# A change to a kernel

A Trainium2 kernel in raw Bass. Each change is traced through the code before it is run; then its result is given, and at the end why.

## The inputs

From the reference program:

~~~python
D_MODEL = 1024
BATCH = 1
SEQ = 512
DEPTH = 1
DEC_BATCH = 8
DEC_SEQ = 8
PAST_LEN = 4096
PAGE_SIZE = 128
D_INNER = 2 * D_MODEL
SSD_HEAD_DIM = 64
SSD_HEADS = D_INNER // SSD_HEAD_DIM
SSD_GROUPS = 4
HEADS_PER_GROUP = SSD_HEADS // SSD_GROUPS
D_STATE = 128
D_CONV = 4
CONV_DIM = D_INNER + 2 * SSD_GROUPS * D_STATE
SSD_CHUNK = 128
MLA_HEADS = 8
Q_LORA = D_MODEL // 4
KV_LORA = D_MODEL // 4
QK_NOPE = 128
ROPE_DIM = 64
V_HEAD = 128
ROPE_THETA = 10000.0
ATTN_SCALE = (QK_NOPE + ROPE_DIM) ** -0.5
Q_BLOCK = 128
N_EXPERTS = 32
TOP_K = 4
D_FF = D_MODEL
SWIGLU_ALPHA = 1.702
SWIGLU_LIMIT = 7.0
MOE_BLOCK = 128
DN_ALPHA = (2 * DEPTH) ** 0.25
DN_BETA = (8 * DEPTH) ** -0.25
LN_EPS = 1e-5
RMS_EPS = 1e-6
IN_SIZES = (Q_LORA, KV_LORA, ROPE_DIM, D_INNER, CONV_DIM, SSD_HEADS, D_MODEL, D_MODEL)
IN_SPLITS = tuple(int(s) for s in np.cumsum(IN_SIZES)[:-1])
D_IN_TOTAL = int(sum(IN_SIZES))
kernel_name = 'hybrid_ssd_mla_moe_deepnorm_step'
~~~

The reference program's inputs, by name, type and shape:

~~~text
x_prompt: float32 [1, 512, 1024]
x_sample: float32 [8, 8, 1024]
cache_kv_latent: float32 [1, 320, 128, 256]
cache_k_rope: float32 [1, 320, 128, 64]
state_ssm: float32 [1, 8, 32, 64, 128]
state_conv: float32 [1, 8, 3, 3072]
page_table: int32 [8, 32]
w_in: float32 [1, 1024, 7776]
ssd_conv_w: float32 [1, 4, 3072]
ssd_conv_b: float32 [1, 3072]
ssd_dt_bias: float32 [1, 32]
ssd_a_log: float32 [1, 32]
ssd_d: float32 [1, 32]
ssd_norm_g: float32 [1, 2048]
mla_q_norm_g: float32 [1, 256]
w_q_b: float32 [1, 256, 1536]
mla_kv_norm_g: float32 [1, 256]
w_kv_b: float32 [1, 256, 2048]
w_branch_a: float32 [1, 2048, 1024]
w_branch_b: float32 [1, 1024, 1024]
w_out: float32 [1, 1024, 1024]
ln1_g: float32 [1, 1024]
ln1_b: float32 [1, 1024]
router_w: float32 [1, 1024, 32]
router_b: float32 [1, 32]
exp_w_gu: float32 [1, 32, 1024, 2048]
exp_b_gu: float32 [1, 32, 2048]
exp_w_down: float32 [1, 32, 1024, 1024]
exp_b_down: float32 [1, 32, 1024]
ln2_g: float32 [1, 1024]
ln2_b: float32 [1, 1024]
~~~

## The kernel

This version passes the check below. Parts that the changes do not touch are left out, as marked.

~~~python
import math
from contextlib import ExitStack, contextmanager
import numpy as np
import concourse.bass as bass
from concourse import mybir
F32 = mybir.dt.float32
F32R = mybir.dt.float32r
I32 = mybir.dt.int32
U32 = mybir.dt.uint32
ALU = mybir.AluOpType
ACT = mybir.ActivationFunctionType
AX = mybir.AxisListType.X
# ... lines 13 to 15 left out
NSEQ, TS = 8, 8
NS = NSEQ * TS
# ... lines 18 to 24 left out
HEADS, NOPE, ROPE, VH = 8, 128, 64, 128
# ... lines 26 to 43 left out
ATT_SCALE = (NOPE + ROPE) ** -0.5
# ... lines 45 to 47 left out
MASKED = -1e30
# ... lines 49 to 58 left out
K_ONE = K_STRICT + P
K_CAUS = K_ONE + P
K_BTRI = K_CAUS + P
K_BALL = K_BTRI + NS
K_BEND = K_BALL + NS
K_BROW = K_BEND + NSEQ
K_BCOL = K_BROW + NSEQ
K_NEW = K_BCOL + NSEQ * NS
K_PAIR = K_NEW + 2 * NS - TS
# ... lines 68 to 75 left out
K_SUB = K_FOLD + HEADS * TS
K_BMOD = K_SUB + 1
K_W = K_BMOD + 4
def constants():
# ... lines 80 to 88 left out
    same = l[:, None] // TS == l[None, :] // TS
# ... lines 90 to 92 left out
    c[:NS, K_BEND:K_BEND + NSEQ] = l[:, None] == s[None, :] * TS + TS - 1
    c[:NS, K_BROW:K_BROW + NSEQ] = l[:, None] // TS == s[None, :]
    c[:, K_BCOL:K_BCOL + NSEQ * NS] = (s[:, None] == l[None, :] // TS).reshape(1, -1)
    t = np.arange(TS)
    c[:, K_NEW:K_PAIR] = MASKED
    c[:HEADS * TS, K_NEW + NS - TS:K_NEW + NS] = np.where(t[None, :] <= np.tile(t, HEADS)[:, None], 0, MASKED)
    c[:, K_FOLD:K_FOLD + HEADS * TS] = r % (HEADS * TS) == np.arange(HEADS * TS)[None, :]
    c[:, K_SUB] = np.arange(P) % 16
    c[:NS, K_BMOD:K_BMOD + 4] = l[:, None] // TS % 4 == np.arange(4)[None, :]
# ... lines 102 to 114 left out
def rope_tables():
    half = ROPE // 2
    inv = np.float32(10000.0) ** (-np.arange(half, dtype=np.float32) / np.float32(half))
    pos = np.concatenate([np.arange(SEQ), np.tile(PAST + np.arange(TS), NSEQ)]).astype(np.float32)
    ang = np.zeros((NT * P, half), np.float32)
    ang[:T] = pos[:, None] * inv[None, :]
    both = np.stack([np.cos(ang), np.sin(ang)]).astype(np.float32)
# ... lines 122 to 133 left out
def stage_latents(nc, io, sb):
# ... lines 135 to 137 left out
    with ExitStack() as ctx:
# ... lines 139 to 152 left out
        banks = ctx.enter_context(nc.psum_tensor("banks", [P, 8, 512], F32))
# ... lines 154 to 161 left out
        K = sb.const
        w_view = io.w_in.rearrange("(k p) n -> p k n", p=P)
        with nc.Block() as block:
            @block.sync
            def _(sp):
# ... lines 167 to 181 left out
                sp.dma_start(gq[:], io.gq.broadcast_to((P, QL))).then_inc(g_in, 16)
                sp.dma_start(gkv, io.gkv.broadcast_to((P, KVL))).then_inc(g_in, 16)
# ... lines 184 to 186 left out
                with nc.allow_non_contiguous_dma(reason="a table of pages"):
                    for j in range(8):
                        sp.dma_start(page[16 * j:16 * (j + 1)], by_page[j:j + 1].broadcast_to((16, NSEQ, 4))).then_inc(page_in, 16)
# ... lines 190 to 319 left out
AHEAD_ROWS = 6
TURNED = 8
BLK = 8
NJ = (KVL + ROPE) // 32
NQ = HEADS * TS
# ... lines 325 to 347 left out
def stage_prompt_attention(nc, io, sb):
    with ExitStack() as ctx:
# ... lines 350 to 364 left out
        neg = buf("neg", [P, 2])
        den = buf("den", [P, 2])
        banks = ctx.enter_context(nc.psum_tensor("banks2", [P, 8, 512], F32))
        K = sb.const
# ... lines 369 to 379 left out
        with nc.Block() as block:
# ... lines 381 to 500 left out
            def _(act):
# ... lines 502 to 526 left out
                for i in range(n_steps + 2):
# ... lines 528 to 535 left out
                    if i < n_steps:
# ... lines 537 to 541 left out
                        act.activation(prob[:, i % 2, 0:n], banks[:, 2 + i % 2, 0:n], ACT.Exp, bias=neg[:, i % 2:i % 2 + 1],
                                       scale=ATT_SCALE, accum_out=den[:, i % 2:i % 2 + 1]).then_inc(expd, 1)
# ... lines 544 to 546 left out
            def _(dve):
                half = ROPE // 2
                for i in range(NT):
# ... lines 550 to 552 left out
                    c = sb.rope[0:n, 0, i, :].unsqueeze(1).broadcast_to((n, HEADS, half))
                    s = sb.rope[0:n, 1, i, :].unsqueeze(1).broadcast_to((n, HEADS, half))
# ... lines 555 to 581 left out
                for i in range(n_steps + 3):
                    if i < n_steps:
# ... lines 584 to 588 left out
                        dve.reduce_max(mx[:, i % 2:i % 2 + 1], banks[:, 2 + i % 2, 0:(q + 1) * P], AX).then_inc(vec, 1)
# ... lines 590 to 592 left out
                        dve.tensor_scalar(neg[:, i % 2:i % 2 + 1], mx[:, i % 2:i % 2 + 1], -ATT_SCALE, None, ALU.mult).then_inc(maxed, 1)
# ... lines 594 to 607 left out
def stage_sample_attention(nc, io, sb):
# ... lines 609 to 612 left out
    PARTS = ((0, 4), (4, 8), (8, NJ))
    with ExitStack() as ctx:
# ... lines 615 to 626 left out
        def landed_by(u):
            s = u % RING
            first = 0 if s < AHEAD_ROWS else 16 if s < TURNED else 32
            return first + 32 * (u // RING)
# ... lines 631 to 635 left out
        prob_new = kept_x(sb)[0:NQ, X_UNITS:].rearrange("p (b n) -> p b n", b=NSEQ)
        top_new = buf("top_new", [NQ, NSEQ])
        mx = buf("mx3", [P, 2])
        neg = buf("neg3", [P, NSEQ, 2])
# ... lines 640 to 645 left out
        probT_new = spare[:, 4096:4096 + 2 * NQ].rearrange("p (a n) -> p a n", a=2)
        c_new = spare[:, KD * T - KVL:KD * T]
        small = spare[:, 4096 + 2 * NQ:KD * T - KVL]
        new = small[0:NQ, 0:NSEQ * TS].rearrange("p (b t) -> p b t", b=NSEQ)
        top, share, share2 = (small[:, NSEQ * (TS + 2 * j):NSEQ * (TS + 2 * j + 2)].rearrange("p (b a) -> p b a", b=NSEQ) for j in range(3))
        moved = prob[0:NQ].rearrange("p (b r) -> p b r", b=NSEQ)
        banks = ctx.enter_context(nc.psum_tensor("banks3", [P, 8, 512], F32))
        K = sb.const
        unit_in = [sem(f"unit_in{i}") for i in range(RING)]
        q_in = [sem("q_in0"), sem("q_in1")]
        keyed, scored = [sem(f"keyed{i}") for i in range(3)], [sem(f"scored{i}") for i in range(3)]
        p_ready, p_out = sem("p_ready"), sem("p_out")
        zeroed, fresh_ready, fresh_put, fresh_expd, fresh_turned, fresh_out = (sem(n) for n in (
            "zeroed3", "fresh_ready", "fresh_put", "fresh_expd", "fresh_turned", "fresh_out"))
        maxed, negd, expd, pv_done, pv_out = (sem(n) for n in ("maxed", "negd", "expd", "pv_done", "pv_out"))
        summed, merged, shifted, weighed, o_turned, ol_out = (sem(n) for n in (
            "summed", "merged", "shifted", "weighed", "o_turned", "ol_out"))
        o_kept, x_in, o_in, val_in = sem("o_kept"), sem("x_in"), sem("o_in"), sem("val_in")
        kept_o = sb.oT[:, :, 0:SEQ]
        with nc.Block() as block:
            @block.sync
            def _(sp):
                sp.dma_start(io.o_rows[:, HEADS - 1], sb.oT[:, HEADS - 1, 0:SEQ]).then_inc(o_kept, 16)
                for b in range(2, NSEQ):
                    sp.wait_ge(scored[2], b - 1)
                    load_queries(sp, io, sb, b, q_in[b % 2])
                sp.wait_ge(pv_done, 5 * 5 + 5)
                sp.dma_start(kept_o, io.o_rows).then_inc(o_in, 16)
                sp.wait_ge(pv_done, 5 * 6 + 2)
                sp.dma_start(kept_x(sb)[:, 0:X_UNITS], io.x_rows[:, 0:X_UNITS]).then_inc(x_in, 16)
                sp.wait_ge(fresh_turned, NSEQ)
                sp.dma_start(kept_x(sb)[:, X_UNITS:], io.x_rows[:, X_UNITS:]).then_inc(x_in, 16)
                sp.wait_ge(pv_done, 5 * 7 + 2)
                w_val = io.wkv.rearrange("(k p) (h d) -> p k h d", p=P, h=HEADS)
                for r in range(2):
                    sp.dma_start(sb.wkv[:, r].rearrange("p (h d) -> p h d", h=HEADS)[:, :, NOPE:], w_val[:, r, :, NOPE:]).then_inc(val_in, 16)
                sp.wait_ge(val_in, 32)
                sp.wait_ge(o_in, 16)
                sp.wait_ge(x_in, 32)
            @block.gpsimd
            def _(pool):
                def more_rows(u):
                    load_rows(pool, io, sb, u, rows_of(u), unit_in[u % RING])
                def more_rots(u):
                    load_rots(pool, io, sb, u, rots_of(u), unit_in[u % RING])
                for u in range(AHEAD_ROWS, TURNED):
                    more_rows(u)
                pool.memset(prob_new, 0.0)
                pool.memset(probT_new[NS:P], 0.0)
                pool.memset(c_new[NS:P], 0.0)
                pool.memset(new_sum[NQ:P], 0.0)
                pool.memset(neg[NQ:P, :, 0], -MASKED).then_inc(zeroed, 1)
                pool.wait_ge(scored[0], 1)
                more_rows(8)
                pool.wait_ge(keyed[2], 1)
                more_rots(8)
                pool.wait_ge(scored[1], 1)
                more_rows(9)
                more_rots(9)
                pool.wait_ge(scored[2], 1)
                pool.wait_ge(o_kept, 16)
                more_rows(10)
                pool.wait_ge(p_ready, 1)
                more_rows(11)
                pool.wait_ge(p_ready, 2)
                more_rots(10)
                more_rots(11)
                for s in range(3, NSEQ):
                    b, u = s - 3, 4 * s
                    pool.wait_ge(keyed[2], b + 2)
                    pool.wait_ge(scored[0], b + 2)
                    more_rots(u)
                    pool.wait_ge(p_ready, 4 * b + 4)
                    more_rots(u + 1)
                    pool.wait_ge(scored[1], b + 2)
                    more_rots(u + 2)
                    pool.wait_ge(scored[2], b + 2)
                    more_rots(u + 3)
                    pool.wait_ge(pv_done, 5 * b + 2)
                    more_rows(u)
                    pool.wait_ge(pv_done, 5 * b + 3)
                    more_rows(u + 1)
                    pool.wait_ge(pv_done, 5 * b + 4)
                    more_rows(u + 2)
                    pool.wait_ge(p_ready, 4 * (b + 1) + 2)
# ... lines 731 to 738 stand in the diff
                        mm = pe.matmul(o, sb.qrS[0:ROPE, b].rearrange("p h t -> p (h t)"), sb.krT[:, at], start=False, stop=True)
                    mm.then_inc(fresh_ready, 1)
                def turn(b, g):
                    pe.wait_ge(expd, 2 * b + g // 2 + 1)
                    if 4 * b + g >= 2:
                        pe.wait_ge(p_out, 4 * b + g - 1)
                    for k in range(4):
                        at = (4 * g + k) * P
                        mm = pe.transpose(banks[:, 4 + g % 2, k * P:(k + 1) * P], prob[:, at:at + P], K[:, K_ID:K_ID + P])
# ... lines 748 to 754 stand in the diff
                    first, end = PARTS[part]
                    if part == 0:
                        if b >= 1:
                            pe.wait_ge(expd, 2 * b)
                        if b >= 2:
                            pe.wait_ge(q_in[b % 2], 64 * (b // 2))
                    pe.wait_ge(keyed[part], b + 1)
                    for j in range(first, end):
                        for c in range(2):
                            for i in range(4):
                                at = slice(32 * i, 32 * (i + 1))
                                mm = pe.matmul(banks[64 * c:64 * (c + 1), i, :], q4[at, b % 2, j, :], keyT[at, j, c * 2 * HALF:(c + 1) * 2 * HALF],
                                               start=(j == 0), stop=(j == NJ - 1))
                    mm.then_inc(scored[part], 1)
                def values(b):
                    if b >= 1:
                        pe.wait_ge(pv_out, b)
                    for m in range(M):
                        e, k = divmod(m, BLK)
                        if m % 4 == 0:
                            pe.wait_ge(p_out, 4 * b + m // 4 + 1)
                        for c in range(2):
                            mm = pe.matmul(banks[64 * c:64 * (c + 1), 6, 0:KVL], probT[:, m, 64 * c:64 * (c + 1)], rows_of(4 * b + 2 * e + c)[:, k, :],
                                           start=(m == 0), stop=(m == M - 1 and c == 1))
                        if m % 4 == 3:
# ... lines 780 to 787 stand in the diff
                    if b < NSEQ:
                        scores(b, 0)
                    if b >= 1:
                        turn(b - 1, 2)
                        turn(b - 1, 3)
                        turn_fresh(b - 1)
                    if b < NSEQ:
                        scores(b, 1)
                        scores(b, 2)
                    if b >= 1:
                        values(b - 1)
                for b in range(NSEQ):
                    pe.wait_ge(weighed, b + 1)
                    for r in range(2):
                        mm = pe.transpose(banks[:, r, b * NQ:(b + 1) * NQ], o_rows[0:NQ, b, r * P:(r + 1) * P], K[0:NQ, K_ID:K_ID + NQ])
                mm.then_inc(o_turned, 1)
            @block.scalar
            def _(act):
                def copies(b):
                    if b >= 1:
                        act.wait_ge(pv_done, 5 * b)
                    for g in range(4):
                        act.wait_ge(p_ready, 4 * b + g + 1)
                        act.activation(probT[:, 4 * g:4 * g + 4, :], banks[:, 4 + g % 2, :].rearrange("p (k n) -> p k n", k=4),
                                       ACT.Copy).then_inc(p_out, 1)
                    act.wait_ge(zeroed, 1)
                    act.wait_ge(fresh_turned, b + 1)
                    act.activation(probT_new[0:NS, b % 2, :], banks[0:NS, 7, 0:NQ], ACT.Copy).then_inc(fresh_out, 1)
                def exponents(b):
                    act.wait_ge(negd, b + 1)
                    for e in range(2):
                        act.activation(prob[:, e * BLK * P:(e + 1) * BLK * P].rearrange("p (k i x) -> p i k x", k=BLK, i=4),
                                       banks[:, 0:4, e * HALF:(e + 1) * HALF].rearrange("p i (k x) -> p i k x", k=BLK),
                                       ACT.Exp, bias=neg[:, b, 1:2], scale=ATT_SCALE, accum_out=part_sum[:, b, e:e + 1]).then_inc(expd, 1)
                    act.activation(prob_new[:, b, TS * b:TS * (b + 1)], new[:, b, :], ACT.Exp, bias=neg[0:NQ, b, 1:2], scale=ATT_SCALE,
                                   accum_out=new_sum[0:NQ, b:b + 1]).then_inc(fresh_expd, 1)
                for b in range(NSEQ + 1):
                    if b >= 1:
                        copies(b - 1)
                    if b < NSEQ:
                        exponents(b)
                act.wait_ge(merged, 3)
                act.activation(share, share, ACT.Exp).then_inc(merged, 1)
                act.wait_ge(merged, 8)
                for b in range(NSEQ):
                    if b == NSEQ - 1:
                        act.wait_ge(pv_out, NSEQ)
                    act.activation(moved[:, b, :], o_rows[NQ:P, b, :], ACT.Copy, scale=share2[NQ:P, b, 0:1]).then_inc(shifted, 1)
                act.wait_ge(o_turned, 1)
                act.activation(sb.olS[:, 1].rearrange("p h (b t) -> p b h t", b=NSEQ),
                               banks[:, 1, :].rearrange("p (b h t) -> p b h t", b=NSEQ, h=HEADS), ACT.Copy).then_inc(ol_out, 1)
            @block.vector
            def _(dve):
                def turn_keys(b, part):
                    first, end = PARTS[part]
                    if b >= 1:
                        dve.wait_ge(scored[part], b)
                    for w in range(4):
                        u, (e, c) = 4 * b + w, divmod(w, 2)
                        if u >= AHEAD_ROWS:
                            dve.wait_ge(unit_in[u % RING], landed_by(u))
                        src = rots_of(u) if part == 2 else rows_of(u)[:, :, 32 * first:32 * end]
                        at = (2 * c + e) * HALF
                        ins = dve.transpose(keyT[:, first:end, at:at + HALF].rearrange("p j (k x) -> p j k x", k=BLK),
                                            src.rearrange("p k (j x) -> p j k x", x=32))
                    ins.then_inc(keyed[part], 1)
                def highest(b):
                    dve.wait_ge(scored[2], b + 1)
                    if b >= 2:
                        dve.wait_ge(negd, b - 1)
                    dve.reduce_max(mx[:, b % 2:b % 2 + 1], banks[:, 0:4, :], mybir.AxisListType.XY).then_inc(maxed, 1)
                    dve.wait_ge(maxed, b + 1)
                    dve.scalar_tensor_tensor(out=neg[:, b, 1:2], in0=mx[:, b % 2:b % 2 + 1], scalar=-ATT_SCALE,
                                             in1=neg[:, b, 0:1], op0=ALU.mult, op1=ALU.min).then_inc(negd, 1)
                def gather(b):
                    dve.wait_ge(pv_done, 5 * b + 5)
# ... lines 864 to 878 stand in the diff
                    if b + 1 < NSEQ:
                        turn_keys(b + 1, 0)
# ... lines 881 to 886 stand in the diff
                dve.wait_ge(fresh_expd, NSEQ)
                dve.wait_ge(negd, NSEQ)
                dve.tensor_copy(stat[:, :, 0], neg[:, :, 1])
                dve.tensor_tensor(whole[:], part_sum[:, :, 0], part_sum[:, :, 1], ALU.add).then_inc(summed, 1)
                dve.wait_ge(summed, 1)
                dve.tensor_tensor(stat[:, :, 1], whole[:], new_sum[:], ALU.add).then_inc(summed, 1)
                dve.wait_ge(summed, 2)
                for q in range(4):
                    ins = dve.tensor_copy(other[32 * ((q + 2) % 4):32 * ((q + 2) % 4) + 32], stat[32 * q:32 * q + 32])
                ins.then_inc(merged, 1)
                dve.wait_ge(merged, 1)
                dve.tensor_tensor(top[:, :, 0:1], stat[:, :, 0:1], other[:, :, 0:1], ALU.min).then_inc(merged, 1)
                dve.wait_ge(merged, 2)
                dve.tensor_tensor(share[:, :, 0:1], top[:, :, 0:1], stat[:, :, 0:1], ALU.subtract)
                dve.tensor_tensor(share[:, :, 1:2], top[:, :, 0:1], other[:, :, 0:1], ALU.subtract).then_inc(merged, 1)
                dve.wait_ge(merged, 4)
                dve.tensor_tensor(share2[:, :, 0:1], share[:, :, 0:1], stat[:, :, 1:2], ALU.mult)
                dve.tensor_tensor(share2[:, :, 1:2], share[:, :, 1:2], other[:, :, 1:2], ALU.mult).then_inc(merged, 1)
                dve.wait_ge(merged, 5)
                dve.tensor_tensor(top[:, :, 1:2], share2[:, :, 0:1], share2[:, :, 1:2], ALU.add).then_inc(merged, 1)
                dve.wait_ge(merged, 6)
                dve.reciprocal(top[:, :, 1:2], top[:, :, 1:2]).then_inc(merged, 1)
                dve.wait_ge(merged, 7)
                dve.tensor_tensor(share2[:, :, 0:1], share[:, :, 0:1], top[:, :, 1:2], ALU.mult).then_inc(merged, 1)
                dve.wait_ge(merged, 8)
                for b in range(NSEQ):
                    if b == NSEQ - 1:
                        gather(NSEQ - 1)
                        dve.wait_ge(pv_out, NSEQ)
                    dve.wait_ge(shifted, b + 1)
                    dve.scalar_tensor_tensor(out=o_rows[0:NQ, b, :], in0=o_rows[0:NQ, b, :], scalar=share2[0:NQ, b, 0:1], in1=moved[:, b, :],
                                             op0=ALU.mult, op1=ALU.add).then_inc(weighed, 1)
                dve.wait_ge(o_turned, 1)
                dve.tensor_copy(sb.olS[:, 0].rearrange("p h (b t) -> p b h t", b=NSEQ),
                                banks[:, 0, :].rearrange("p (b h t) -> p b h t", b=NSEQ, h=HEADS)).then_inc(ol_out, 1)
def stage_merge(nc, io, sb, gate_col, w, x_of, nk, tag):
    with ExitStack() as ctx:
        sem = ctx.enter_context(signals(nc, "merge" + tag))
        buf = lambda n, s, d=F32: ctx.enter_context(nc.sbuf_tensor(n + tag, s, d))
        ns = nk
        w_raw = buf("w_raw", [P, KD + ns, P])
        w_hi, w_lo = buf("w_mhi", [P, 2, KD + ns, P], F32R), buf("w_mlo", [P, 2, KD + ns, P], F32R)
        x_hi, x_lo = sb.x_hi, sb.x_lo
        y_hi, y_lo = buf("y_mhi", [P, nk, T], F32R), buf("y_mlo", [P, nk, T], F32R)
        sig = buf("sig", [P, 2, T])
        banks = ctx.enter_context(nc.psum_tensor("banks" + tag, [P, 8, 512], F32))
        w_in_, y_w_in, gate_low = sem("w_in"), sem("y_w_in"), sem("gate_low")
        gate_high = sem("gate_high")
        w_high, w_low, t_high, t_low = sem("w_high"), sem("w_low"), sem("t_high"), sem("t_low")
        o_ready, o_out = sem("o_ready"), sem("o_out")
        gate_ready, y_ready, sig_out, prod_out = sem("gate_ready"), sem("y_ready"), sem("sig_out"), sem("prod_out")
        n_m = D // P
        gate_view = io.w_in.rearrange("(k p) n -> p k n", p=P)
        w_view = w.rearrange("(k p) n -> p k n", p=P)
        tiles = [(sb.xT[:, k, :], x_hi, x_lo, k) for k in range(KD)] + [(x_of(k), y_hi, y_lo, k) for k in range(ns)]
        with nc.Block() as block:
            @block.sync
            def _(sp):
                for m in range(n_m):
                    if m >= 1:
                        sp.wait_ge(w_low, m)
                    if m == 4:
                        sp.wait_ge(t_low, KD)
                        sp.dma_start(conv_first(sb), io.w_in.rearrange("(k p) n -> p k n", p=P)[:, :, C_X:C_X + 256]).then_inc(sb.conv_in, 16)
                    sp.dma_start(w_raw[:, 0:KD, :], gate_view[:, :, gate_col + m * P:gate_col + (m + 1) * P]).then_inc(w_in_, 16)
                    sp.dma_start(w_raw[:, KD:KD + ns, :], w_view[:, :, m * P:(m + 1) * P]).then_inc(y_w_in, 16)
            @block.tensor
            def _(pe):
                def products(m, k0, n, hi, lo, bank):
                    for k in range(n):
                        if m == 0:
                            pe.wait_ge(t_low, k0 + k + 1)
                        for wp, parts in ((w_hi, (hi, lo)), (w_lo, (hi,))):
                            for part in parts:
                                for piece in range(2):
                                    mm = pe.matmul(banks[:, bank + piece, 0:H2], wp[:, m % 2, k0 + k, :], part[:, k, piece * H2:(piece + 1) * H2],
                                                   start=(k == 0 and wp is w_hi and part is hi), stop=(k == n - 1 and wp is w_lo))
                    return mm
                for h in range(HEADS):
                    if h >= 4:
# ... lines 967 to 1049 left out
def stage_merge_a(nc, io, sb, sem):
    NR, NW = 2, 2
    NM = D // P
    with ExitStack() as ctx:
# ... lines 1054 to 1061 left out
        banks = ctx.enter_context(nc.psum_tensor("banks_a", [P, 8, 512], F32))
# ... lines 1063 to 1067 left out
        def split_of(t, x, spare, first):
            if t // KD != 1:
                return x[:, t % KD, :]
            return spare[:, t - KD, :] if t < KD + KW else first[:, t - KD - KW, :]
# ... lines 1072 to 1171 left out
def stage_conv(nc, io, sb):
# ... lines 1173 to 1175 left out
    LS = TS + KC - 1
    with ExitStack() as ctx:
# ... lines 1178 to 1197 left out
        all_tiles = lambda t: t[:].unsqueeze(1).broadcast_to((P, NT, SH))
        banks = ctx.enter_context(nc.psum_tensor("banks5", [P, 8, 512], F32))
# ... lines 1200 to 1211 left out
        with nc.Block() as block:
            @block.sync
            def _(sp):
# ... lines 1215 to 1217 left out
                for t, src in ((dt_b, io.dt_bias), (a_b, io.a_log), (d_b, io.d_skip)):
                    sp.dma_start(t[:], src.broadcast_to((P, SH))).then_inc(vec_in, 16)
# ... lines 1220 to 1230 left out
                for first, end in ((0, LAST - 1), (LAST - 1, LAST)):
                    cols = slice(512 * first, 512 * end)
                    sp.wait_ge(last_out, end)
# ... lines 1234 to 1240 left out
            def _(pe):
# ... lines 1242 to 1246 left out
                def cumulate():
                    pe.wait_ge(prep_v, 6)
                    for i in range(NT):
                        n = ROWS[i]
                        pe.matmul(banks[0:n, 7, i * SH:(i + 1) * SH], tri(i, n), dta[0:n, i, :], start=True, stop=True)
                        end = sb.const[0:n, K_ONE:K_ONE + n] if i < 4 else sb.const[0:n, K_BALL:K_BALL + n]
                        pe.matmul(banks[0:n, 7, (NT + i) * SH:(NT + i + 1) * SH], end, dta[0:n, i, :], start=True, stop=True)
# ... lines 1254 to 1342 left out
            def _(dve):
# ... lines 1344 to 1401 left out
                for m in range(NCT):
# ... lines 1403 to 1416 left out
                    for k in range(KC):
                        wk = smallT[:, m, W0 + k:W0 + k + 1]
                        xp, xs = pre[:, s, k:k + SEQ], sample(s)[:, :, k:k + TS]
# ... lines 1420 to 1429 left out
                    dve.tensor_copy(lastT[:, m, KC - 1:NO].rearrange("p (b k) -> p b k", b=NSEQ), sample(s)[:, :, TS:LS]).then_inc(kept, 1)
# ... lines 1431 to 1435 left out
def stage_ssd(nc, io, sb):
    with ExitStack() as ctx:
        sem = ctx.enter_context(signals(nc, "ssd"))
        buf = lambda n, s: ctx.enter_context(nc.sbuf_tensor(n, s, F32))
        K = sb.const
# ... lines 1441 to 1464 left out
        banks = ctx.enter_context(nc.psum_tensor("banks6", [P, 8, 512], F32))
# ... lines 1466 to 1483 left out
        with nc.Block() as block:
            @block.sync
            def _(sp):
# ... lines 1487 to 1493 left out
                def decays(k):
# ... lines 1495 to 1497 left out
                    sp.dma_start(dec[0:n, k % 3, :, 0:n], io.acs_rows[at:at + HG, 0:n].unsqueeze(0).broadcast_to((n, HG, n))).then_inc(dec_in[k % 3], 16)
# ... lines 1499 to 1530 left out
            def _(pool):
                for k in range(N):
# ... lines 1533 to 1539 left out
                    for o, f in ((xdt, sb.dt[0:n, i]), (xend, w_end[0:n, i]), (xd, d_b[0:n])):
                        ins = pool.tensor_tensor(heads(o[0:n, k % 2], n), x, f[:, g * HG:(g + 1) * HG].unsqueeze(2).broadcast_to((n, HG, PD)), ALU.mult)
                    ins.then_inc(scaled, 1)
                    if i == NT - 1:
                        if g >= 1:
                            pool.wait_ge(st_ready, NT * g)
                        pool.tensor_tensor(c_of.rearrange("p (a b) x -> p a b x", a=2),
                                           sb.xbcT[:, 20 + g, SEQ:T].rearrange("p (a x) -> p a x", a=2).unsqueeze(2).broadcast_to((P, 2, 4, 32)),
                                           K[:, K_BCOL:K_BCOL + NSEQ * NS].rearrange("p (b n) -> p b n", b=NSEQ)[:, 0:4, 0:32].unsqueeze(1).broadcast_to((P, 2, 4, 32)),
                                           ALU.mult)
                        pool.wait_ge(cb_out, k + 1)
                        pool.tensor_tensor(b_of[:], b_t[0:NS, k % 2, :].unsqueeze(1).broadcast_to((NS, 4, NST)),
                                           K[0:NS, K_BMOD:K_BMOD + 4].unsqueeze(2).broadcast_to((NS, 4, NST)), ALU.mult).then_inc(of_seq, 1)
                        pool.wait_ge(e_out, g + 1)
                        for j in range(4):
                            pool.wait_ge(hT_ready, 4 * g + j + 1)
                            for b in (j, j + 4):
                                ins = pool.tensor_tensor(h0[:, :, b, :], h0[:, :, b, :], e_seq[:, :, b:b + 1].broadcast_to((P, 4, NST)), ALU.mult)
                            ins.then_inc(aged, 1)
            @block.tensor
            def _(pe):
                def inputs(k):
# ... lines 1562 to 1577 left out
                    if i == NT - 1:
                        for h in range(HG):
                            q, half = h // 2, PD * (h % 2)
                            e_h = e_end[0:n, i, g * HG + h:g * HG + h + 1].broadcast_to((n, PD))
# ... lines 1582 to 1794 left out
            def _(dve):
# ... lines 1796 to 1813 left out
                def weigh(k):
# ... lines 1815 to 1818 left out
                    dve.tensor_tensor(seg, seg, cb[0:n, 0:n].unsqueeze(1).broadcast_to((n, HG, n)), ALU.mult).then_inc(w_out, 1)
                for k in range(N + 1):
# ... lines 1821 to 1844 left out
                    if k >= 1:
# ... lines 1846 to 1866 left out
                        dve.tensor_tensor(heads(y[0:n, j % 2, :], n), heads(banks[0:n, 5, :], n), e_acs[0:n, i, hs].unsqueeze(2).broadcast_to((n, HG, PD)),
# ... lines 1868 to 1880 left out
                        if i < NT - 1:
                            dve.wait_ge(st_ready, j + 1)
                            dve.tensor_tensor(heads(stT[:], P), heads(stT[:], P), e_end[:, i, hs].unsqueeze(2).broadcast_to((P, HG, PD)), ALU.mult).then_inc(st_step, 1)
# ... lines 1884 to 1922 left out
def stage_choose(nc, io, sb, sem):
    with ExitStack() as ctx:
        buf = lambda n, s, d=F32: ctx.enter_context(nc.sbuf_tensor(n, s, d))
        K = sb.const
# ... lines 1927 to 1944 left out
        flag, pos, over, before = buf("flag", [E, 4]), buf("pos", [E, 4]), buf("over", [E, 2]), buf("before", [E, 2])
# ... lines 1946 to 1953 left out
        banks = ctx.enter_context(nc.psum_tensor("banks7", [P, 8, 512], F32))
# ... lines 1955 to 1968 left out
        bc = lambda t: t.broadcast_to((P, NT, E))
        part_of = lambda i: (sb.x_hi, sb.x_lo) if i % 2 == 0 else (sb.h_hi, sb.h_lo)
        sel_row = sel.rearrange("p i e -> p (i e)")
        with nc.Block() as block:
            @block.sync
            def _(sp):
# ... lines 1975 to 1978 left out
                sp.dma_start(g_b, io.g1.broadcast_to((P, D))).then_inc(gb_in, 16)
                sp.dma_start(b_b, io.b1.broadcast_to((P, D))).then_inc(gb_in, 16)
                sp.dma_start(wr[:], io.wr.rearrange("(k p) n -> p k n", p=P)).then_inc(wr_in, 16)
                sp.dma_start(br[:], io.br.broadcast_to((P, E))).then_inc(wr_in, 16)
# ... lines 1983 to 1988 left out
                sp.dma_start(io.slots[NEMPTY:NEMPTY + P].unsqueeze(0), empty[0:1]).then_inc(cleared, 16)
                sp.dma_start(io.slots[0:NEMPTY].rearrange("(e j c) a -> e j c a", e=E, c=P),
                             empty[:].unsqueeze(1).broadcast_to((E, CAP // P, P, 2))).then_inc(cleared, 16)
                for rows in (io.y_sum, io.h_rows):
                    sp.dma_start(rows[T:T + P].rearrange("r (q n) -> r q n", n=ZW),
                                 zero.unsqueeze(1).broadcast_to((P, D // ZW, ZW))).then_inc(cleared, 16)
# ... lines 1995 to 2007 left out
            def _(pool):
# ... lines 2009 to 2014 left out
                pool.tensor_copy(sb.b_all[2 * E:P, 0:2 * D], K[2 * E:P, K_STRICT:K_STRICT + 1].broadcast_to((P - 2 * E, 2 * D))).then_inc(b_low, 1)
# ... lines 2016 to 2181 left out
            def _(dve):
# ... lines 2183 to 2264 left out
                then(dve.reduce_sum(few[:], gt, AX))
                then(dve.tensor_scalar(few[:], few[:], -1.0, float(TOPK), ALU.mult, ALU.add))
                then(dve.tensor_tensor(run, run, bc(few[:].unsqueeze(2)), ALU.is_le))
# ... lines 2268 to 2277 left out
                dve.tensor_tensor(token_of[:], K[:, K_VAL:K_VAL + NT].unsqueeze(2).broadcast_to((P, NT, 2)),
                                  rank[:, :, 0:1].broadcast_to((P, NT, 2)), ALU.subtract)
# ... lines 2280 to 2282 left out
                dve.reduce_sum(over[:, 0:1], flag[:], AX).then_inc(flagged, 1)
                dve.reduce_sum(over[:, 1:2], flag[:], AX).then_inc(flagged, 1)
                dve.wait_ge(expd, 2)
                then(dve.tensor_tensor(ex, ex, sel, ALU.mult))
                then(dve.reduce_sum(total[:], ex, AX))
                then(dve.tensor_scalar(total[:], total[:], 1e-30, None, ALU.max))
                then(dve.reciprocal(total[:], total[:]))
                then(dve.tensor_tensor(ex, ex, bc(total[:].unsqueeze(2)), ALU.mult))
                dve.tensor_tensor(vals[:, :, :, 0], K[:, K_VAL:K_VAL + NT].unsqueeze(2).broadcast_to((P, NT, LISTED)), rank[:, :, 0:LISTED], ALU.subtract)
# ... lines 2292 to 2304 left out
                then(dve.reduce_sum(run_more, begun, AX))
                dve.tensor_copy(sb.n_over[:], run_more).then_inc(noted, 1)
                dve.wait_ge(matched, 1)
                dve.tensor_tensor(found, pos[:].unsqueeze(2).broadcast_to((E, 4, NOVF + 2)),
                                  K[0:E, K_ITEM:K_ITEM + NOVF + 2].unsqueeze(1).broadcast_to((E, 4, NOVF + 2)), ALU.is_equal).then_inc(matched, 1)
                dve.tensor_tensor(place, rank, K[:, K_BASE:K_BASE + E].unsqueeze(1).broadcast_to((P, NT, E)), ALU.add)
                then(dve.tensor_tensor(pick, run, sel, ALU.mult))
                many = (P, TOPK, NT, E)
                then(dve.tensor_tensor(picks, pick.unsqueeze(1).broadcast_to(many),
                                       K[:, K_ITEM:K_ITEM + TOPK].unsqueeze(2).unsqueeze(3).broadcast_to(many), ALU.is_equal))
                then(dve.tensor_tensor(parts, picks, place.unsqueeze(1).broadcast_to(many), ALU.mult))
                then(dve.reduce_sum(slot_f[:], parts, AX))
                dve.tensor_copy(sb.slot[:].rearrange("p i k -> p k i"), slot_f[:]).then_inc(noted, 1)
                then(dve.tensor_tensor(parts, picks, ex.unsqueeze(1).broadcast_to(many), ALU.mult))
                then(dve.reduce_sum(gate_f[:], parts, AX))
# ... lines 2320 to 2333 left out
def stage_experts_combine(nc, io, sb):
# ... lines 2335 to 2338 left out
    with ExitStack() as ctx:
        sem = ctx.enter_context(signals(nc, "experts"))
        buf = lambda n, s, d=F32: ctx.enter_context(nc.sbuf_tensor(n, s, d))
        K = sb.const
# ... lines 2343 to 2348 left out
        banks = ctx.enter_context(nc.psum_tensor("banks9", [P, 8, 512], F32))
# ... lines 2350 to 2384 left out
        def items(eng, body, first=0, before_more=None):
            for it in range(first, PEELED):
# ... lines 2387 to 2406 left out
        with nc.Block() as block:
            @block.sync
            def _(sp):
# ... lines 2410 to 2434 left out
                sp.dma_start(g_b, io.g2.broadcast_to((P, D))).then_inc(gain_in, 16)
                sp.dma_start(b_b, io.b2.broadcast_to((P, D))).then_inc(gain_in, 16)
# ... lines 2437 to 2441 left out
            def _(pool):
# ... lines 2443 to 2449 left out
                def choose(e, par):
                    pool.tensor_copy(pick[:, par, :], K[:, bass.ds(e + K_PICK, 1)].broadcast_to((P, P))).then_inc(picked, 1)
# ... lines 2452 to 2715 left out
def program(nc, io):
    with ExitStack() as ctx:
# ... lines 2718 to 2723 left out
        with ExitStack() as att:
# ... lines 2725 to 2729 left out
            sb.qlS = abuf("qlS", [P, 2, NSEQ, HEADS, TS])
            sb.qrS = abuf("qrS", [ROPE, NSEQ, HEADS, TS])
# ... lines 2732 to 2734 left out
            with ExitStack() as hold:
                sb.rows_ahead = hold.enter_context(nc.sbuf_tensor("rows_ahead", [P, AHEAD_UNITS - 2, BLK, KVL], F32))
                sb.q4 = hold.enter_context(nc.sbuf_tensor("q4", [P, 2, NJ, NQ], F32))
# ... lines 2738 to 2792 left out
_OUTS = [(1, SEQ, D), (NSEQ, TS, D), (1, 1, SEQ, KVL), (1, 1, SEQ, ROPE), (1, 1, SH, PD, NST), (1, 1, KC - 1, CONV),
         (1, NSEQ, TS, KVL), (1, NSEQ, TS, ROPE), (1, NSEQ, SH, PD, NST), (1, NSEQ, KC - 1, CONV)]
def io_of(nc, ins, outs):
# ... lines 2796 to 2843 left out
    io.q_rows = scratch("q_rows", (NSEQ, 32, NJ, NQ))
# ... lines 2845 to 2863 left out
~~~

## The check

Each version is built for the chip and then run in the instruction-level simulator with its race detector on. The run must end, and the outputs must be finite and agree with the reference within bounds. A version can fail by a data race, a semaphore race, a deadlock, NaN or inf, wrong values, a read of memory that it has not written, or a refusal by the build. The simulator fills memory that was never written with NaN and refuses most reads of bytes that still belong to an earlier tile.

## Change 1, to the kernel above

~~~diff
--- before.py
+++ after.py
@@ -731,8 +731,10 @@
                     more_rows(u + 3)
             @block.tensor
             def _(pe):
-                def fresh():
-                    for b in range(NSEQ):
+                def fresh(first, end):
+                    if first > 0:
+                        pe.wait_ge(fresh_put, 1)
+                    for b in range(first, end):
                         at, o = slice(SEQ + TS * b, SEQ + TS * (b + 1)), banks[0:NQ, 7, TS * b:TS * (b + 1)]
                         for r in range(2):
                             pe.matmul(o, sb.qlS[:, r, b].rearrange("p h t -> p (h t)"), sb.cT[:, r, at], start=(r == 0), stop=False)
@@ -748,7 +750,9 @@
                     mm.then_inc(p_ready, 1)
                 def turn_fresh(b):
                     pe.wait_ge(fresh_expd, b + 1)
-                    if b >= 1:
+                    if b == 0:
+                        pe.wait_ge(fresh_put, 4)
+                    else:
                         pe.wait_ge(fresh_out, b)
                     pe.transpose(banks[0:NS, 7, 0:NQ], prob_new[:, b, :], K[0:NQ, K_ID:K_ID + NQ]).then_inc(fresh_turned, 1)
                 def scores(b, part):
@@ -780,8 +784,10 @@
                             mm.then_inc(pv_done, 1)
                     pe.wait_ge(fresh_out, b + 1)
                     pe.matmul(banks[0:NQ, 6, 0:KVL], probT_new[:, b % 2, :], c_new, start=False, stop=True).then_inc(pv_done, 1)
-                fresh()
+                fresh(0, 1)
                 for b in range(NSEQ + 1):
+                    if b == 1:
+                        fresh(1, NSEQ)
                     if b >= 1:
                         turn(b - 1, 0)
                         turn(b - 1, 1)
@@ -864,15 +870,18 @@
                     dve.tensor_copy(o_rows[:, b, :], banks[:, 6, 0:KVL]).then_inc(pv_out, 1)
                 for part in range(3):
                     turn_keys(0, part)
+                def fresh_tops(first, end):
+                    n = 0 if first == 0 else 3
+                    dve.wait_ge(fresh_ready, 1 if first == 0 else 2)
+                    dve.tensor_tensor(new[:, first:end, :], banks[0:NQ, 7, TS * first:TS * end].rearrange("p (b t) -> p b t", t=TS),
+                                      K[0:NQ, K_NEW + NS - TS:K_NEW + NS].unsqueeze(1).broadcast_to((NQ, end - first, TS)), ALU.add).then_inc(fresh_put, 1)
+                    dve.wait_ge(fresh_put, n + 1)
+                    dve.reduce_max(top_new[:, first:end], new[:, first:end, :], AX).then_inc(fresh_put, 1)
+                    dve.wait_ge(fresh_put, n + 2)
+                    dve.tensor_scalar(neg[0:NQ, first:end, 0], top_new[:, first:end], -ATT_SCALE, None, ALU.mult).then_inc(fresh_put, 1)
+                    dve.wait_ge(fresh_put, n + 3)
                 dve.wait_ge(zeroed, 1)
-                dve.wait_ge(fresh_ready, 1)
-                dve.tensor_tensor(new, banks[0:NQ, 7, 0:NS].rearrange("p (b t) -> p b t", b=NSEQ),
-                                  K[0:NQ, K_NEW + NS - TS:K_NEW + NS].unsqueeze(1).broadcast_to((NQ, NSEQ, TS)), ALU.add).then_inc(fresh_put, 1)
-                dve.wait_ge(fresh_put, 1)
-                dve.reduce_max(top_new[:], new, AX).then_inc(fresh_put, 1)
-                dve.wait_ge(fresh_put, 2)
-                dve.tensor_scalar(neg[0:NQ, :, 0], top_new[:], -ATT_SCALE, None, ALU.mult).then_inc(fresh_put, 1)
-                dve.wait_ge(fresh_put, 3)
+                fresh_tops(0, 1)
                 for b in range(NSEQ):
                     if b >= 2:
                         gather(b - 2)
@@ -881,6 +890,9 @@
                     highest(b)
                     if b + 1 < NSEQ:
                         turn_keys(b + 1, 1)
+                    if b == 0:
+                        fresh_tops(1, NSEQ)
+                    if b + 1 < NSEQ:
                         turn_keys(b + 1, 2)
                 gather(NSEQ - 2)
                 dve.wait_ge(expd, 2 * NSEQ)
~~~

### Trace

1. The diff, hunk by hunk.
 - Hunk 1: `fresh` takes `(first, end)`; a nonzero `first` waits `fresh_put >= 1`. It touches PSUM bank 7, columns 8b to 8b+8, partitions 0-63, and `fresh_ready`.
 - Hunk 2: `turn_fresh(0)` gains a wait `fresh_put >= 4`; b >= 1 keeps `fresh_out >= b`.
 - Hunk 3: PE calls `fresh(0, 1)` before its loop and `fresh(1, NSEQ)` at the head of trip b = 1.
 - Hunk 4: the DVE block becomes `fresh_tops(first, end)`, touching `new`, `top_new`, `neg[0:NQ, first:end, 0]`, `fresh_put`; `fresh_tops(0, 1)` runs first.
 - Hunk 5: `fresh_tops(1, NSEQ)` runs in trip b = 0, between `turn_keys(1, 1)` and `turn_keys(1, 2)`.

2. PE order by hand.
 - Before the loop: b = 0 group, three matmuls into bank 7 columns 0:8, `fresh_ready` = 1.
 - Trip 0: `scores(0,0)`, `scores(0,1)`, `scores(0,2)`, needing `keyed[*] >= 1`.
 - Trip 1: wait `fresh_put >= 1`; groups b = 1..7 into columns 8:64; `fresh_ready` = 2; `turn(0,0)`, `turn(0,1)`, `scores(1,0)`, `turn(0,2)`, `turn(0,3)`, `turn_fresh(0)`, `scores(1,1)`, `scores(1,2)`, `values(0)`.
 - Trip 8: no scores, only the turns, `turn_fresh(7)` and `values(7)`.
 `mm.then_inc(fresh_ready, 1)` stands after the b loop, so each call gives one increment.

3. DVE order by hand.
 - `turn_keys(0, 0..2)`, wait `zeroed`, then `fresh_tops(0,1)`: n = 0, wait `fresh_ready >= 1`, `fresh_put` 1, 2, 3 with a wait after each.
 - Trip 0: `turn_keys(1,0)`, `highest(0)`, `turn_keys(1,1)`, then `fresh_tops(1,8)`: n = 3, wait `fresh_ready >= 2`, `fresh_put` 4, 5, 6 with waits for 4, 5, 6. Then `turn_keys(1,2)`.
 - Trip 1 and later have no fresh work; trip 7 skips all `turn_keys`.

4. Can DVE and PE wait on each other? `fresh_tops(1,8)` needs PE at the head of trip 1, which needs the three scores of batch 0 and `fresh_put` 1. Those need `keyed[*]` = 1 and `fresh_tops(0,1)`, both earlier on DVE. `turn(0,0)` needs `expd` 1, which needs `negd` 1 from `highest(0)`, also earlier. `turn_fresh(0)` needs `fresh_put` 4; DVE reaches it after `turn_keys(1,0)` and `turn_keys(1,1)`, whose scored waits are 1.
 Their unit waits are for u = 6 and 7 at 16 each, from the loop `for u in range(AHEAD_ROWS, TURNED)` that GpSimd issues first. `scores(1,2)` needs `keyed[2]` = 2, after `fresh_tops(1,8)`, which by then needs nothing later of PE. ACT's `copies(0)` follows `exponents(0)`, and `exponents(0)` needs only `negd` 1. GpSimd's waits on `keyed[2] >= 2` are for unit 12 onward, not for batch 1's units. The graph has no cycle.

5. Bank 7: does PE overwrite columns 0:8, or collide with the DVE read? The PSUM page of the Trainium skill says two engines on one bank and quadrant collide even at different columns, so disjoint columns are not enough. The first DVE read carries the increment to 1, and `pe.wait_ge(fresh_put, 1)` holds the second writes until it has completed. The second DVE read waits `fresh_ready >= 2`, attached to the last PE matmul; the same skill says matmuls complete in program order. Between that matmul and the next bank 7 write stands `turn_fresh(0)`, whose new wait is `fresh_put >= 4`, exactly the second `tensor_tensor`. `fresh_expd >= 1` alone would no longer prove it, since batch 0's exponent now precedes that read. The added line closes it.

6. `turn_fresh(1)` onward: `fresh_out >= b` means ACT has read the previous transpose. Nothing else on the printed lines names bank 7; scores use 0-3, turns 4-5, values 6.

7. Accumulation bits. Each b opens with `start=(r == 0)` and closes before the next opens. The first matmul of b = 1 clears the bank's bits, not its data; columns 0:8 have been read anyway. Within a group, two later matmuls find their bits set and add. Sound.

8. Does every `neg[:, b, 0:1]` exist before `highest(b)` reads it? For b = 0, partitions 0-63 come from `fresh_tops(0,1)` with a wait for 3; partitions 64-127 from the memset under `zeroed`. For b = 1..7, `fresh_tops(1,8)` writes `neg[0:64, 1:8, 0]` and waits for 6 before `highest(1)`. `new[:, b, :]` reaches ACT through `negd >= b + 1`, incremented after those waits.

9. ACT may now run `exponents(0)` while DVE runs `fresh_tops(1,8)`. ACT reads `new[:, 0, :]` (elements 0-7) and `neg[:, 0, 1]` (element 1); DVE writes `new` elements 8-63 and `neg` elements 2, 4, .. 14. No byte is shared. `prob_new`, `new_sum` and `part_sum` are not DVE's here. No conflict.

10. Semaphores. `fresh_put` is raised only by DVE, each increment after a wait for the previous one, so threshold 1 and threshold 4 each have one increment that meets them. `fresh_ready` 2 follows `fresh_put` 1, which follows DVE's wait on 1. No ambiguity.

11. Shapes. First call: `new[:, 0:1, :]` is [64,1,8], PSUM columns 0:8 split by t = 8 into [64,1,8], mask broadcast to (64,1,8). Second: columns 8:64 into [64,7,8], mask (64,7,8). Reduction outputs are [64,1] and [64,7]; `neg` slices match. Only one tensor input is in PSUM, and both inputs start at partition 0. Legal for VectorE.

12. Moved reads: `fresh(1, 8)` reads `sb.qlS`, `sb.qrS`, `sb.cT`, `sb.krT` after batch 0's scores. Does anything refill those bytes meanwhile? The newly early fills of rows are `more_rows(8)` after `scored[0] >= 1`, `more_rows(9)` after `scored[1]`, `more_rows(10)` after `scored[2]` and `o_kept`. Formerly scored[0] implied all of `fresh`; now it does not. `more_rows(11)` waits `p_ready >= 1`, issued after the second `fresh`.
 `rows_of` is left out. A unit of rows is BLK x KVL = 8 x 256 = 2048 floats per partition. `qlS` has 2 x 512 = 1024 and `qrS` 512 on 64 partitions, each its own tensor, so neither holds a unit. `cT` is indexed [P, r, token] with r in 0..1 and 576 tokens, 1152 floats, also too small. The printed reloads name `oT`, `kept_x` and `wkv` as the buffers borrowed. The definition stays unseen; nothing printed puts a unit over these four.

13. Rots 8 to 11 wait `keyed[2] >= 1` first, which frees batch 0's rots. TURNED = 8 fits a ring of eight whose slots already held data when the old `fresh` ran, so a shared byte there is not indicated. `load_queries` for b = 2 writes `q4`, which `fresh` does not read.

14. Weighing. The order, counts, bytes and shapes all close. The riskiest new access is the batch 0 transpose over bank 7 beside DVE's late read, closed by `pe.wait_ge(fresh_put, 4)`. The residual doubt is the unseen placement of rows 8 to 10 against the moved operands. The forecast is a pass.

Verdict before the run: it passes the check (chance of passing: 85 in 100).

### Result

The version passed the check. It also gave the right result on a Trainium2 chip.

## Why change 1 passed

A near version failed with a data race:

~~~text
PsumBankConflict: PSUM bank conflict (core 0): PE WRITE(banks3) and the earlier DVE READ(banks3) both use PSUM bank 7, partitions 0-31, and nothing orders them: the earlier instruction is DVE instruction #349 and engine PE is only synchronized with DVE instructions through #348.
Prior Instruction I-3863 : DVE TensorTensor wait:S[sample_attention_fresh_ready]>=1 out=[dt.float32@mergedT_set+4224:[[4608, 64], [1, 8]]] in=[dt.float32@banks3_set+3584:[[4096, 64], [1, 8]], dt.float32@const_set+1352:[[1750, 64], [1, 8]]] op=AluOpType.add  update:S[sample_attention_fresh_put]++1
[cut]
~~~

From that version to this one:

~~~diff
--- before.py
+++ after.py
@@ -733,4 +733,6 @@
             def _(pe):
                 def fresh(first, end):
+                    if first > 0:
+                        pe.wait_ge(fresh_put, 1)
                     for b in range(first, end):
                         at, o = slice(SEQ + TS * b, SEQ + TS * (b + 1)), banks[0:NQ, 7, TS * b:TS * (b + 1)]
~~~

The likeliest break is PSUM bank 7. `fresh(0, 1)` fills columns 0:8, VectorE reads them, and TensorE then writes columns 8:64 of the same bank and quadrants. The PSUM page states the rule: two engines may not access one bank and quadrant at once, even at disjoint columns.

`pe.wait_ge(fresh_put, 1)` under `if first > 0:` holds the second writes until the first `tensor_tensor`, which carries that increment, has completed. The near version lacks only these two lines. Its message names bank 7, partitions 0-31, with PE's write against DVE #349. That instruction reads `banks3_set+3584`, which is 7 x 512, with `[1, 8]`: the first batch's eight columns. PE was synchronized only through #348. The message prints no PE instruction; the differing lines point to `fresh(1, NSEQ)`.

The later overlap, the second VectorE read against the first transpose into bank 7, is closed by `pe.wait_ge(fresh_put, 4)`. Batch 0's `fresh_expd` can now come before that read. A version without this wait is not run.

The trace in hindsight. Step 5 decided it, with the same bank, the same VectorE read and the wait that the near version lacks.

Step 13's "a ring of eight" fits the rots alone: rots of unit 8 wait `keyed[2] >= 1`, after batch 0's are read, and rots of unit 12 wait `keyed[2] >= 2`, after batch 1's. `RING`, which counts the unit semaphores, is longer: `landed_by` has `else 32` for s of 8 or more, which a ring of eight never reaches, and rows of unit 12 wait `pv_done >= 2`, from batch 0's values, which fits a ring of 12. TURNED is the bound at which the start of that ladder changes from 16 to 32.

Steps 12 and 13 rest on left-out definitions: `rows_of` and `rots_of` are not printed. The pass, with the chip's right result, settles the doubt about early refills over the operands of `fresh` for this build. Steps 2, 4 and 10 hold: no deadlock and no ambiguous wait appeared.

To carry over. When a block that fills one PSUM bank is split so another engine reads the first part before the second is written, check that a wait orders that read before the later writes, disjoint columns notwithstanding, and recheck the next writer of the bank against the moved read.
